# A change to a kernel

A Trainium2 kernel in raw Bass. Each change is traced through the code before it is run; then its result is given, and at the end why.

## The inputs

From the reference program:

~~~python
D_MODEL = 1024
BATCH = 1
SEQ = 256
DEPTH = 2
N_META = 16
GRID_W = 64
NORM_EPS = 1e-6
SC_WIDTH = D_MODEL // 2
SC_KERNEL = 3
GLA_HEADS = 4
GLA_DV = (D_MODEL // 2) // GLA_HEADS
GLA_DK = GLA_DV // 2
GLA_GATE_RANK = 16
GLA_GATE_TAU = 16.0
GLA_CHUNK = 64
MIX_SPLIT_SIZES = [SC_WIDTH] * 3 + [GLA_HEADS * GLA_DK] * 2 + [GLA_HEADS * GLA_DV] * 2 + [GLA_GATE_RANK] * 2
MIX_IN = sum(MIX_SPLIT_SIZES)
ATT_HEAD_DIM = 64
ATT_HEADS = D_MODEL // ATT_HEAD_DIM
ATT_KV_HEADS = 4
ATT_GROUP = ATT_HEADS // ATT_KV_HEADS
ATT_BLOCK = 128
ROPE_THETA = 10000.0
ATT_IN = ATT_HEADS * ATT_HEAD_DIM + 2 * ATT_KV_HEADS * ATT_HEAD_DIM
MOE_GROUPS = 4
MOE_EXPERTS_PER_GROUP = 8
N_EXPERTS = MOE_GROUPS * MOE_EXPERTS_PER_GROUP
MOE_TOP_K = 2
MOE_D_FF = 256
N_EVEN = (DEPTH + 1) // 2
N_ODD = DEPTH // 2
kernel_name = "hybrid_conv_gla_axialgqa_hmoe_encoder"
_drawn_inputs = setup_inputs
def setup_inputs(seed: int = 0) -> dict:
    key = jax.random.key(seed)
    ks = jax.random.split(key, 24)
    nrm = lambda k, shape, scale: jax.random.normal(k, shape, jnp.float32) * scale
    gain = lambda k, shape: 1.0 + 0.02 * jax.random.normal(k, shape, jnp.float32)
    D = D_MODEL
    return {
        "x": nrm(ks[0], (BATCH, SEQ, D), 1.0),
        "meta_tokens": nrm(ks[1], (N_META, D), 1.0),
        "norm_mix": gain(ks[2], (DEPTH, D)),
        "norm_ffn": gain(ks[3], (DEPTH, D)),
        "norm_final": gain(ks[4], (D,)),
        "sc_w_in": nrm(ks[5], (N_EVEN, D, MIX_IN), D ** -0.5),
        "sc_conv_w": nrm(ks[6], (N_EVEN, SC_KERNEL, SC_WIDTH), SC_KERNEL ** -0.5),
        "gla_w_gate_fwd": nrm(ks[7], (N_EVEN, GLA_GATE_RANK, GLA_HEADS * GLA_DK), GLA_GATE_RANK ** -0.5),
        "gla_b_gate_fwd": nrm(ks[8], (N_EVEN, GLA_HEADS * GLA_DK), 0.1),
        "gla_w_gate_bwd": nrm(ks[9], (N_EVEN, GLA_GATE_RANK, GLA_HEADS * GLA_DK), GLA_GATE_RANK ** -0.5),
        "gla_b_gate_bwd": nrm(ks[10], (N_EVEN, GLA_HEADS * GLA_DK), 0.1),
        "gla_norm_w": gain(ks[11], (N_EVEN, GLA_DV)),
        "sc_w_out": nrm(ks[12], (N_EVEN, SC_WIDTH + GLA_HEADS * GLA_DV, D), (SC_WIDTH + GLA_HEADS * GLA_DV) ** -0.5),
        "att_w_in": nrm(ks[13], (N_ODD, D, ATT_IN), D ** -0.5),
        "att_q_norm": gain(ks[14], (N_ODD, ATT_HEAD_DIM)),
        "att_k_norm": gain(ks[15], (N_ODD, ATT_HEAD_DIM)),
        "att_w_out": nrm(ks[16], (N_ODD, ATT_HEADS * ATT_HEAD_DIM, D), (ATT_HEADS * ATT_HEAD_DIM) ** -0.5),
        "moe_w_group": nrm(ks[17], (DEPTH, D, MOE_GROUPS), D ** -0.5),
        "moe_b_group": nrm(ks[18], (DEPTH, MOE_GROUPS), 0.01),
        "moe_w_expert": nrm(ks[19], (DEPTH, D, N_EXPERTS), D ** -0.5),
        "moe_b_expert": nrm(ks[20], (DEPTH, N_EXPERTS), 0.01),
        "moe_w_gate": nrm(ks[21], (DEPTH, N_EXPERTS, D, MOE_D_FF), D ** -0.5),
        "moe_w_up": nrm(ks[22], (DEPTH, N_EXPERTS, D, MOE_D_FF), D ** -0.5),
        "moe_w_down": nrm(ks[23], (DEPTH, N_EXPERTS, MOE_D_FF, D), MOE_D_FF ** -0.5),
    }
def setup_inputs(seed=0):
    import zlib
    import numpy as np
    out = dict(_drawn_inputs(seed))
    spreads = {}
    factors = {'norm_final': 2.876,
     'att_q_norm': 5.905,
     'att_k_norm': 8.0,
     'moe_b_group': 3.386,
     'moe_b_expert': 4.371}
    for name, (base, spread) in spreads.items():
        noise = np.random.default_rng([zlib.crc32(name.encode()), seed]).standard_normal(out[name].shape)
        drawn = base * np.exp(spread * noise) if base else spread * noise
        out[name] = __import__('jax').numpy.asarray(drawn.astype(out[name].dtype))
    for name, factor in factors.items():
        out[name] = (out[name] * factor).astype(out[name].dtype)
    return out
~~~

## The kernel

This version passes the check below. Parts that the changes do not touch are left out, as marked.

~~~python
import concourse.bass as bass
from concourse import mybir
from contextlib import ExitStack
def build_program(nc: bass.Bass, A: dict, out: bass.AP):
    f32 = mybir.dt.float32
    f32r = mybir.dt.float32r
    u32 = mybir.dt.uint32
    i32 = mybir.dt.int32
    ALU = mybir.AluOpType
    ACT = mybir.ActivationFunctionType
    X = mybir.AxisListType.X
    P = 128
# ... lines 13 to 18 left out
    HEADS, DV, DK, C = 4, 128, 64, 64
    RANK = A["gla_w_gate_fwd"].shape[1]
    QH, KVH, HD = 16, 4, 64
    G, EPG, F = 4, 8, 256
# ... lines 23 to 25 left out
    NORM_TILES = [[0, 1, 2], [0, 1, 2], [0, 1, 2], [1, 2], [1, 2]]
# ... lines 27 to 43 left out
    def used(it, kind, e, half=0):
# ... lines 45 to 53 left out
    PRIMED = 1
    ctx = ExitStack()
    with ctx:
# ... lines 57 to 59 left out
        def sem(name):
            if name not in made:
                made[name] = ctx.enter_context(nc.semaphore(name))
            return made[name]
# ... lines 64 to 75 left out
        stats = sb("stats", [P, 5, 4, 3])
# ... lines 77 to 86 left out
        n_iter = sb("n_iter", [P, 3], i32)
        junk = sb("junk", [P, DV])
# ... lines 89 to 123 left out
        before = consts[:, 640:768]
        ones = consts[:, 768:896]
        iota = consts[:, 896:1024]
        valid = consts[:, 1024:1027]
# ... lines 128 to 164 left out
        sel = carve(3, P)
# ... lines 166 to 175 left out
        onehot = carve(3, G)
        expg = carve(3, G)
        esel = carve(3, EPG)
        picked = carve(3, G, EPG)
        gates = carve(3, EPG)
        gtmp = carve(3, EPG)
        key = carve(1, 4)[:, 0, :]
        rstat = carve(12, 4)
        B = [ctx.enter_context(nc.psum_tensor(f"bank{i}", [P, W], f32)) for i in range(8)]
        def chain(eng, name):
            n = [0]
            def link(ins):
                n[0] += 1
                ins.then_inc(sem(name), 1)
                eng.wait_ge(sem(name), n[0])
            return link
        block = ctx.enter_context(nc.Block())
        def upto(n):
            return sum(len(t) for t in NORM_TILES[:n])
        def hnT_count(n):
            return sum(len(t) * (1 if i % 2 else 2) for i, t in enumerate(NORM_TILES[:n]))
# ... lines 197 to 205 left out
        def low_mix(eng, ops, l, u):
            n = mix_unit(l, 0, 0) + u
            slot = (MIX_SLOT0[l] + u) % RING
            eng.wait_ge(sem("mix_hi"), n + 1)
            ops.tensor_tensor(mix_lo[slot][:, :], raw[slot][:, :], mix_hi[u % MIX_BUFS][:, :].bitcast(f32), ALU.subtract)\
               .then_inc(sem("mix_lo"), 1)
        def wait_mix_read(eng, l, b):
            kind, count = MIX_READ[l][b]
            eng.wait_ge(sem("proj_ps"), PROJ[kind] + count)
        def scale_heads(link, ops, x, first, gn):
            n = x.shape[1]
            link(ops.tensor_tensor(x, x, hstat[:, 3, first:first + n].unsqueeze(2).to_broadcast([P, n, HD]), ALU.mult))
            link(ops.tensor_tensor(x, x, gn.unsqueeze(1).to_broadcast([P, n, HD]), ALU.mult))
        def rotate(link, ops, x, dst, t, tmp):
# ... lines 220 to 222 left out
            c = rope[:, 0, t, :].unsqueeze(1).to_broadcast([P, nh, 32])
            s = rope[:, 1, t, :].unsqueeze(1).to_broadcast([P, nh, 32])
            ops.tensor_tensor(ta[:, :, 0:32], x0, c, ALU.mult)
            ops.tensor_tensor(ta[:, :, 32:64], x1, s, ALU.mult)
            ops.tensor_tensor(tb[:, :, 0:32], x0, s, ALU.mult)
            link(ops.tensor_tensor(tb[:, :, 32:64], x1, c, ALU.mult))
            ops.tensor_tensor(dst[:, :, 0:HD:2], ta[:, :, 0:32], ta[:, :, 32:64], ALU.subtract)
            link(ops.tensor_tensor(dst[:, :, 1:HD:2], tb[:, :, 0:32], tb[:, :, 32:64], ALU.add))
        def subtract(eng, ops, l, it, j):
            eng.wait_ge(sem(f"w_hi{l}"), it * NU + j + 1)
# ... lines 233 to 236 left out
        def _(sp):
# ... lines 238 to 253 left out
            def unit(l, g, j):
                kind, e, half = UNITS[j]
                dst = raw[(MOE_SLOT0[l] + j) % RING]
                if kind == "gu":
                    gu = dst[:, :].rearrange("p (u c n) -> p u c n", u=2, c=4)
                    for u, name in enumerate(("moe_w_gate", "moe_w_up")):
                        src = A[name][l].rearrange("(g e) (p c) n -> g e p c n", g=G, c=KC)[bass.ds(g, 1), e, :, 4 * half:4 * half + 4, :]
                        sp.dma_start(gu[:, u], src.rearrange("g p c n -> p (g c) n")).then_inc(sem(f"raw{l}_{j % RING}"), 16)
                else:
                    src = A["moe_w_down"][l].rearrange("(g e) (p c) n -> g e p c n", g=G, c=2)[bass.ds(g, 1), e]
# ... lines 264 to 271 left out
            for l in range(2):
# ... lines 273 to 294 left out
                with sp.Fori(1, G) as g:
                    group(g, g, False)
                sp.wait_ge(sem("n_iter_ready"), l + 1)
                n_next = sp.value_load(n_iter[0:1, l:l + 1], min_val=G, max_val=3 * G)
                with sp.If(n_next > G):
                    with sp.Fori(G, n_next, G) as it0:
                        with sp.Fori(0, G) as g:
                            group(g, it0 + g, False)
                if l == 0:
                    before_last0 = sp.value_load(n_iter[0:1, 2:3], min_val=G - 1, max_val=3 * G - 1)
# ... lines 305 to 309 left out
        def _(pool):
# ... lines 311 to 332 left out
            for l in range(2):
                pool.dma_start(w_route[l][:, :, 0:G], A["moe_w_group"][l].rearrange("(p c) n -> p c n", c=KC)).then_inc(sem("route_in"), 16)
                pool.dma_start(w_route[l][:, :, G:36], A["moe_w_expert"][l].rearrange("(p c) n -> p c n", c=KC)).then_inc(sem("route_in"), 16)
                pool.dma_start(b_route[:, l, 0:G], A["moe_b_group"][l:l + 1, :].broadcast_to([P, G])).then_inc(sem("route_in"), 16)
                pool.dma_start(b_route[:, l, G:36], A["moe_b_expert"][l:l + 1, :].broadcast_to([P, 32])).then_inc(sem("route_in"), 16)
            for n in range(1, 5):
# ... lines 339 to 342 left out
                if n == 3:
# ... lines 344 to 346 left out
                    pool.wait_ge(sem("head_rstd"), 5)
                    scale_heads(link, nc.gpsimd, qs[:, 2:4].rearrange("p i h d -> p (i h) d"), 32, qk_gain[:, 0, :])
                    for i in range(2):
                        rotate(link, nc.gpsimd, qs[:, 2 + i], qs[:, 2 + i], 1 + i, rot_pool)
                    pool.sem_inc(sem("pool_step"), 1)
                    low_mix(pool, nc.gpsimd, 1, 8)
                    low_mix(pool, nc.gpsimd, 1, 9)
                if n in (2, 4):
                    l = n // 2 - 1
                    pool.wait_ge(sem("n_iter_ready"), l + 1)
                    n_it = pool.value_load(n_iter[0:1, l:l + 1], min_val=G, max_val=3 * G)
# ... lines 358 to 382 stand in the diff
                act.wait_ge(sem("norm_var"), n + 1)
                nc.scalar.activation(stats[:, n, 2, :], stats[:, n, 1, :], ACT.Sqrt).then_inc(sem("norm_std"), 1)
            def transposes_out(n):
                for i, t in enumerate(NORM_TILES[n]):
                    m = TILE_N[t]
                    for half in range(1 if n % 2 else 2):
                        act.wait_ge(sem("hnT_ps"), 2 * (upto(n) + i) + half + 1)
                        dst = hnT if n % 2 else hnT_hi
                        nc.scalar.activation(dst[:, 4 * half:4 * half + 4, TILE_AT[t]:TILE_AT[t] + m],
                                             B[half][:, :].rearrange("p (c n) -> p c n", c=4)[:, :, 0:m], ACT.Copy).then_inc(sem("hnT_act"), 1)
            def round_mix(l, b, half):
# ... lines 394 to 404 left out
            norm(0)
# ... lines 406 to 444 left out
            for m in range(4):
# ... lines 446 to 448 left out
                act.wait_ge(sem("clear"), 2)
# ... lines 450 to 467 left out
            for i, t in enumerate((1, 2, 0)):
                n = TILE_N[t]
                act.wait_ge(sem("o_ps"), i + 1)
                for hd in range(HEADS):
                    src = B[[6, 0, 6][i] + hd % 2][0:n, (hd // 2) * DV:(hd // 2 + 1) * DV]
                    nc.scalar.activation(junk[0:n, :], src, ACT.Square,
                                         accum_out=oss[0:n, i, 0, hd:hd + 1]).then_inc(sem("o_ss"), 1)
                    act.wait_ge(sem("o_ss"), 4 * i + hd + 1)
                act.wait_ge(sem("o_var"), i + 1)
                nc.scalar.activation(oss[0:n, i, 2, :], oss[0:n, i, 1, :], ACT.Sqrt).then_inc(sem("o_std"), 1)
                act.wait_ge(sem("ybT_ps"), i + 1)
                nc.scalar.activation(hnT_hi[:, 4:8, TILE_AT[t]:TILE_AT[t] + n],
                                     B[[6, 0, 6][i]][:, :].rearrange("p (c n) -> p c n", c=4)[:, :, 0:n], ACT.Copy).then_inc(sem("feat_hi"), 1)
            round_mix(0, 7, 1)
            def moe(l):
# ... lines 483 to 501 stand in the diff
                    y_out(l, it, nadd)
                    todo = BUFS
                    for e in range(EPG):
                        while todo < NU and todo - BUFS <= AT["gu", e, 1]:
                            if todo - BUFS == AT["gu", e, 0] and e >= 2:
                                heT_high(l, it, e - 2)
                            round_weights(l, it, todo)
                            todo += 1
                        act.wait_ge(sem(f"w_used{l}"), used(it, "gu", e, 1))
                        if e < 2:
                            act.wait_ge(sem(f"he_ready{l}"), PRIMED + it * EPG)
                        else:
                            act.wait_ge(sem(f"he_ready{l}"), PRIMED + it * EPG + e - 1)
                        nc.scalar.activation(act_g[:, e % 2, :], B[2 + e % 2][:, 0:F], ACT.Silu).then_inc(sem(f"silu{l}"), 1)
                    for half in range(2):
                        if half == 0:
                            with act.If(n_it > it + 1):
                                round_weights(l, it + 1, 0)
                        heT_high(l, it, EPG - 2 + half)
                        if half == 0:
                            with act.If(n_it > it + 1):
# ... lines 523 to 528 stand in the diff
                                     ACT.Copy).then_inc(sem(f"x_hi{l}"), 1)
            def y_out(l, s, nadd):
                act.wait_ge(sem(f"w_used{l}"), s * NU + BUFS)
                act.wait_ge(sem(f"sc_ps{l}"), PRIMED + s * nadd)
                nc.scalar.activation(ysum[:, 0:W], B[5][:, :], ACT.Copy).then_inc(sem(f"y_act{l}"), 1)
            def round_weights(l, it, j):
                count, per = raw_count(j)
                act.wait_ge(sem(f"raw{l}_{j % RING}"), it * per + count)
                act.wait_ge(sem(f"w_used{l}"), it * NU + j + 1)
                nc.scalar.activation(w_hi[j % BUFS][:, :], raw[(MOE_SLOT0[l] + j) % RING][:, :], ACT.Copy).then_inc(sem(f"w_hi{l}"), 1)
            def heT_high(l, it, e):
                act.wait_ge(sem(f"heT_ps{l}"), it * EPG + e + 1)
                if e >= 2:
                    act.wait_ge(sem(f"w_used{l}"), used(it, "d", e - 2))
                else:
# ... lines 544 to 551 stand in the diff
            round_mix(1, 1, 0)
            def head_root(nth, lo, hi):
                act.wait_ge(sem("head_var"), nth)
                nc.scalar.activation(hstat[:, 2, lo:hi], hstat[:, 1, lo:hi], ACT.Sqrt).then_inc(sem("head_std"), 1)
            def q_raw(n, i):
                act.wait_ge(sem("proj_ps"), PROJ[("q1", "q2")[n]] + i + 1)
                qb = B[[5, 6, 0, 7][2 * n + i]][:, :].rearrange("p (h d) -> p h d", h=8)
                nc.scalar.activation(qsq[:, n, 8 * i:8 * i + 8, :], qb, ACT.Square).then_inc(sem("q_raw"), 1)
                nc.scalar.activation(qs[:, 2 * n + i], qb, ACT.Copy).then_inc(sem("q_raw"), 1)
            def kv_raw(t):
                act.wait_ge(sem("proj_ps"), PROJ["kv"] + t + 1)
                kb = B[2 + t][:, 0:256].rearrange("p (h d) -> p h d", h=KVH)
# ... lines 564 to 609 left out
            q_raw(1, 1)
            for u in range(16):
                if 0 < u < 15:
                    exps(u + 1)
                pT_out(u)
                if u:
                    oT_high(u - 1)
                if u == 0:
                    head_root(5, 32, 48)
                if u == 8:
                    round_mix(1, 4, 0)
                if u == 6:
# ... lines 622 to 629 stand in the diff
            def norm(n):
                tiles = NORM_TILES[n]
                dve.wait_ge(sem("norm_ss"), upto(n + 1))
                nc.vector.tensor_scalar(stats[:, n, 1, :], stats[:, n, 0, :], 1.0 / D, EPS, ALU.mult, ALU.add).then_inc(sem("norm_var"), 1)
                dve.wait_ge(sem("norm_std"), n + 1)
                link(nc.vector.reciprocal(stats[:, n, 3, :], stats[:, n, 2, :]))
                if n:
                    dve.wait_ge(sem("gain_in"), 16 * n)
                else:
                    dve.wait_ge(sem("gain0_in"), 16)
                for t in tiles:
                    m = TILE_N[t]
                    nc.vector.scalar_tensor_tensor(hn[0:m, t, :], h[0:m, t, :], stats[0:m, n, 3, t:t + 1], gain[0:m, :],
                                                   ALU.mult, ALU.mult).then_inc(sem("hn_ready"), 1)
            def transposes_out(n):
                for i, t in enumerate(NORM_TILES[n]):
# ... lines 646 to 657 left out
            nc.vector.memset(stats[:, :, :, :].rearrange("p a b c -> p (a b c)"), 1.0).then_inc(sem("clear"), 1)
            nc.vector.memset(z[:, :, :].rearrange("p a b -> p (a b)"), 0.0).then_inc(sem("clear"), 1)
            norm(0)
            dve.wait_ge(sem("w_g_in"), 16)
            link(nc.vector.tensor_copy(w_g_hi[:, :, :], w_g_in[:, :, :]))
            nc.vector.tensor_tensor(w_g_lo[:, :, :], w_g_in[:, :, :], w_g_hi[:, :, :].bitcast(f32), ALU.subtract).then_inc(sem("clear"), 1)
# ... lines 664 to 668 left out
            for t in range(3):
                n = TILE_N[t]
                dve.wait_ge(sem("la_ln"), t + 1)
                link(nc.vector.tensor_scalar(la[0:n, t, :], B[t][0:n, :], 0.0, 1.0 / TAU, ALU.min, ALU.mult))
                nc.vector.scalar_tensor_tensor(la[0:n, t, :], la_tmp2[0:n, 0:W], -1.0 / TAU, la[0:n, t, :], ALU.mult, ALU.add).then_inc(sem("la_ready"), 1)
            dve.wait_ge(sem("gla_params_in"), 128)
            for t in range(3):
# ... lines 676 to 678 left out
                nc.vector.tensor_tensor(r4, r4, gla_gain[0:n, :].unsqueeze(1).to_broadcast([n, HEADS, DV]), ALU.mult).then_inc(sem("rs_ready"), 1)
# ... lines 680 to 686 left out
            for d in range(2):
                nc.vector.tensor_tensor(E[:, 2 * d:2 * d + 2, :], E[:, 2 * d:2 * d + 2, :], qT[:, :, :], ALU.mult).then_inc(sem("qk_dec"), 1)
                nc.vector.tensor_tensor(Ei[:, 2 * d:2 * d + 2, :], Ei[:, 2 * d:2 * d + 2, :], kT[:, :, :], ALU.mult).then_inc(sem("qk_dec"), 1)
            for t in range(3):
                n = TILE_N[t]
                dve.wait_ge(sem("kend_exp"), t + 1)
                for d in range(2):
                    ke = kend[0:n, t, 256 * d:256 * d + 256]
                    nc.vector.tensor_tensor(ke, ke, ktok[0:n, t, :], ALU.mult).then_inc(sem("kend"), 1)
            for m in range(4):
# ... lines 697 to 699 left out
                nc.vector.tensor_tensor(zz, B[6 + m % 2][:, 0:T], zz, ALU.mult).then_inc(sem("z_ready"), 1)
            dve.wait_ge(sem("z_ready"), 4)
            dve.wait_ge(sem("gla_params_in"), 128)
            for tap in range(3):
                for m in range(4):
                    src = z[:, m, tap:tap + T]
                    if tap == 0:
                        last = nc.vector.tensor_scalar(conv[:, m, :], src, conv_w[:, 0, m:m + 1], None, ALU.mult)
                    else:
                        last = nc.vector.scalar_tensor_tensor(conv[:, m, :], src, conv_w[:, tap, m:m + 1], conv[:, m, :],
                                                       ALU.mult, ALU.add)
                link(last)
            for m in range(4):
                dve.wait_ge(sem("proj_ps"), PROJ["ab"] + m + 1)
                nc.vector.tensor_tensor(ya[:, m, :], B[6 + m % 2][:, 0:T], conv[:, m, :], ALU.mult).then_inc(sem("ya_ready"), 1)
            for k in range(8):
# ... lines 716 to 720 left out
                for m in range(2):
                    for hh in range(2):
# ... lines 723 to 727 left out
                        else:
                            nc.vector.scalar_tensor_tensor(new, state[rows, 4 * d + i - 1, m, :], decay[rows, 2 * d + m, j:j + 1], got,
                                                           ALU.mult, ALU.add).then_inc(sem("state"), 1)
            def mask_scores(i, t):
                n = TILE_N[t]
                for hd in range(HEADS):
# ... lines 734 to 736 left out
                    nc.vector.tensor_tensor(masked[0:n, hd, :].rearrange("p (d c) -> p d c", d=2)[:, :, 0:n],
                                            B[2 + hd][0:n, 0:256].rearrange("p (d c) -> p d c", d=2)[:, :, 0:n],
                                            fwd_bwd[0:n, :].rearrange("p (d c) -> p d c", d=2)[:, :, 0:n], ALU.mult).then_inc(sem("masked"), 1)
            def head_norm(i, t):
                n = TILE_N[t]
                dve.wait_ge(sem("o_ss"), 4 * i + 4)
                nc.vector.tensor_scalar(oss[0:n, i, 1, :], oss[0:n, i, 0, :], 1.0 / DV, EPS, ALU.mult, ALU.add).then_inc(sem("o_var"), 1)
# ... lines 744 to 746 left out
                for hd in range(HEADS):
                    src = B[[6, 0, 6][i] + hd % 2][0:n, (hd // 2) * DV:(hd // 2 + 1) * DV]
                    nc.vector.scalar_tensor_tensor(yb[0:n, t, hd * DV:(hd + 1) * DV], src, oss[0:n, i, 3, hd:hd + 1],
                                                   rs[0:n, t, hd * DV:(hd + 1) * DV], ALU.mult, ALU.mult).then_inc(sem("yb_ready"), 1)
# ... lines 751 to 765 left out
            for half in range(2):
                for t in range(3):
                    n = TILE_N[t]
                    k = 3 * half + t
                    dve.wait_ge(sem("proj_ps"), PROJ["out0"] + k + 1)
                    hh = h[0:n, t, half * W:(half + 1) * W]
                    nc.vector.tensor_tensor(hh, B[[2, 3, 4, 5, 0, 1][k]][0:n, :], hh, ALU.add).then_inc(sem("h_mixed0"), 1)
            def moe(l):
                n = 1 + 2 * l
                tiles = NORM_TILES[n]
                a, b = tiles[0], tiles[-1] + 1
                NT = b - a
# ... lines 778 to 783 stand in the diff
                nc.vector.tensor_copy(logitsT[0:36, TILE_AT[a]:T], B[7][0:36, TILE_AT[a]:T]).then_inc(sem("logitsT"), 1)
                dve.wait_ge(sem("logits_ps"), l + 1)
                link(nc.vector.tensor_tensor(logits[:, a:b, :], B[6][:, 0:108].rearrange("p (t n) -> p t n", t=3)[:, a:b, :],
                                             b_route[:, l, :].unsqueeze(1).to_broadcast([P, NT, 36]), ALU.add))
                link(nc.vector.tensor_copy(padded[:, a:b, 0:G], logits[:, a:b, 0:G]))
                for t in tiles:
                    link(nc.vector.max(top_g[:, t, :], padded[:, t, :]))
                nc.vector.tensor_tensor(expg[:, a:b, :], logits[:, a:b, 0:G], top_g[:, a:b, 0:1].to_broadcast([P, NT, G]),
                                        ALU.subtract).then_inc(sem("gl_shift"), 1)
                for t in tiles:
                    link(nc.vector.max_index(idx_g[:, t, :], top_g[:, t, :], padded[:, t, :]))
                gidx = rstat[:, 0, a:b]
                link(nc.vector.tensor_copy(gidx.unsqueeze(2), idx_g[:, a:b, 0:1]))
                link(nc.vector.tensor_tensor(onehot[:, a:b, :], iota[:, 0:G].unsqueeze(1).to_broadcast([P, NT, G]),
                                             gidx.unsqueeze(2).to_broadcast([P, NT, G]), ALU.is_equal))
# ... lines 799 to 804 stand in the diff
                for t in tiles:
                    link(nc.vector.max(top_e[:, t, :], esel[:, t, :]))
                nc.vector.tensor_tensor(rstat[:, 3, a:b].unsqueeze(2), top_e[:, a:b, 1:2], top_e[:, a:b, 0:1],
                                        ALU.subtract).then_inc(sem("top_diff"), 1)
                for t in tiles:
                    link(nc.vector.max_index(idx_e[:, t, :], top_e[:, t, :], esel[:, t, :]))
                link(nc.vector.tensor_copy(rstat[:, 1:3, a:b], idx_e[:, a:b, 0:2].rearrange("p t k -> p k t")))
                dve.wait_ge(sem("gl_exp"), l + 1)
                link(nc.vector.tensor_reduce(rstat[:, 5, a:b], expg[:, a:b, :], X, ALU.add))
                link(nc.vector.reciprocal(rstat[:, 5, a:b], rstat[:, 5, a:b]))
                dve.wait_ge(sem("top_exp"), l + 1)
                link(nc.vector.tensor_scalar(rstat[:, 6, a:b], rstat[:, 4, a:b], 1.0, None, ALU.add))
                link(nc.vector.reciprocal(rstat[:, 6, a:b], rstat[:, 6, a:b]))
                link(nc.vector.tensor_tensor(rstat[:, 6, a:b], rstat[:, 6, a:b], rstat[:, 5, a:b], ALU.mult))
                link(nc.vector.tensor_tensor(rstat[:, 7, a:b], rstat[:, 6, a:b], rstat[:, 4, a:b], ALU.mult))
                iota8 = iota[:, 0:EPG].unsqueeze(1).to_broadcast([P, NT, EPG])
                for k, dst in ((0, gates), (1, gtmp)):
# ... lines 822 to 830 stand in the diff
                link(nc.vector.tensor_tensor(rstat[:, 9, 1:2], rstat[:, 9, 1:2], rstat[:, 9, 2:3], ALU.add))
# ... lines 832 to 855 stand in the diff
                    nc.vector.tensor_tensor(x_lo[:, part, :], B[half][:, :].rearrange("p (c n) -> p c n", c=4),
                                            x_hi[:, part, :].bitcast(f32), ALU.subtract).then_inc(sem(f"x_lo{l}"), 1)
                def slot_gates_out(it):
                    dve.wait_ge(sem(f"gates_ps{l}"), it + 1)
                    nc.vector.tensor_copy(slot_gates[:, :], B[7][:, 0:EPG]).then_inc(sem(f"slot_gates{l}"), 1)
                def y_out(s):
                    dve.wait_ge(sem(f"w_used{l}"), s * NU + BUFS)
                    dve.wait_ge(sem(f"sc_ps{l}"), PRIMED + s * nadd)
                    nc.vector.tensor_copy(ysum[:, W:D], B[6][:, :]).then_inc(sem(f"y_dve{l}"), 1)
                def add_tokens(s, half):
                    for i, t in enumerate(tiles):
                        k = half * NT + i
                        n = TILE_N[t]
                        dve.wait_ge(sem(f"sc_ps{l}"), PRIMED + s * nadd + k + 1)
# ... lines 870 to 879 stand in the diff
                    lower_weights(l, it, 2)
                    y_out(it)
                    dve.wait_ge(sem(f"slot_gates{l}"), it + 1)
                    todo = BUFS
                    for e in range(EPG):
                        while todo < NU and todo - BUFS <= AT["gu", e, 1]:
                            if todo - BUFS == AT["gu", e, 0] and e >= 2:
                                heT_low(l, it, e - 2)
                            todo = lower_weights(l, it, todo)
                        dve.wait_ge(sem(f"silu{l}"), it * EPG + e + 1)
                        if e >= 2:
                            dve.wait_ge(sem(f"heT_ps{l}"), it * EPG + e - 1)
                        nc.vector.scalar_tensor_tensor(he[:, e % 2, :], act_g[:, e % 2, :], slot_gates[:, e:e + 1], B[2 + e % 2][:, F:2 * F],
                                                       ALU.mult, ALU.mult).then_inc(sem(f"he_ready{l}"), 1)
# ... lines 894 to 898 left out
                        if e == 5:
                            select(it + 1)
                    with dve.If(n_it > it + 1):
                        lower_weights(l, it + 1, 0)
                    heT_low(l, it, EPG - 2)
                    with dve.If(n_it > it + 1):
                        lower_weights(l, it + 1, 1)
                    x_low(it + 1, 0)
                    heT_low(l, it, EPG - 1)
                    x_low(it + 1, 1)
                    dve.wait_ge(sem(f"he_ready{l}"), PRIMED + it * EPG + EPG)
                    slot_gates_out(it + 1)
                y_out(n_it)
                add_tokens(n_it, 0)
                add_tokens(n_it, 1)
                dve.wait_ge(sem(f"h_added{l}"), PRIMED + n_it * nadd + nadd)
                dve.sem_inc(sem("h_moe"), 1)
            def lower_weights(l, it, j):
                if j not in POOL_UNITS:
                    subtract(dve, nc.vector, l, it, j)
                return j + 1
            def heT_low(l, it, e):
                dve.wait_ge(sem(f"heT_hi{l}"), it * EPG + e + 1)
                nc.vector.tensor_tensor(heT_lo[:, e % 2, :, :], B[4][:, 0:2 * P].rearrange("p (c n) -> p c n", c=2),
                                        heT_hi[:, e % 2, :, :].bitcast(f32), ALU.subtract).then_inc(sem(f"heT{l}"), 1)
            moe(0)
            norm(2)
            transposes_out(2)
            dve.wait_ge(sem("att_params_in"), 48)
            link(nc.vector.tensor_scalar(qk_gain[:, 0, :], qk_gain[:, 0, :], HD ** -0.5, None, ALU.mult))
            def head_var(sq, first):
                at = slice(first, first + sq.shape[1])
                link(nc.vector.tensor_reduce(hstat[:, 0, at], sq, X, ALU.add))
                nc.vector.tensor_scalar(hstat[:, 1, at], hstat[:, 0, at], 1.0 / HD, EPS, ALU.mult, ALU.add).then_inc(sem("head_var"), 1)
# ... lines 933 to 941 left out
            for i in range(2):
                rotate(link, nc.vector, qs[:, i], qs[:, i], 1 + i, rot_dve)
                dve.sem_inc(sem("rotated"), 1)
# ... lines 945 to 951 left out
            def maxima(u):
                for o in range(2):
                    dve.wait_ge(sem("s_ps"), 2 * u + o + 1)
                    nc.vector.tensor_reduce(att_max[:, 2 * u + o:2 * u + o + 1], B[2 * (u % 2) + o][:, 0:T], X, ALU.max, negate=True).then_inc(sem("s_max"), 1)
            def normalise(u):
                dve.wait_ge(sem("p_exp"), 2 * u + 2)
                link(nc.vector.reciprocal(att_rcp[:, 2 * u:2 * u + 2], att_sum[:, 2 * u:2 * u + 2]))
                for o in range(2):
                    pr = probs[:, 2 * (u % 2) + o, :]
                    nc.vector.tensor_scalar(pr, pr, att_rcp[:, 2 * u + o:2 * u + o + 1], None, ALU.mult).then_inc(sem("p_ready"), 1)
# ... lines 962 to 988 left out
            for half in range(2):
                for i in range(2):
# ... lines 991 to 993 left out
                    nc.vector.tensor_tensor(hh, B[k][:, :], hh, ALU.add).then_inc(sem("h_mixed1"), 1)
            moe(1)
            norm(4)
        @block.tensor
        def _(pe):
            mm = nc.tensor.matmul
            def transposes(n):
                for i, t in enumerate(NORM_TILES[n]):
# ... lines 1002 to 1032 left out
            pe.wait_ge(sem("clear"), 3)
# ... lines 1034 to 1173 left out
            def moe(l):
                n = 1 + 2 * l
                tiles = NORM_TILES[n]
                a, b = tiles[0], tiles[-1] + 1
                NT = b - a
# ... lines 1179 to 1183 left out
                for c in range(KC):
                    last = mm(B[7][0:36, TILE_AT[a]:T], w_route[l][:, c, :], hnT[:, c, TILE_AT[a]:T], start=(c == 0), stop=(c == KC - 1))
                last.then_inc(sem("logitsT_ps"), 1)
                pe.wait_ge(sem("logitsT"), l + 1)
                for t in tiles:
                    last = nc.tensor.transpose(B[6][:, 36 * t:36 * t + 36], logitsT[0:36, TILE_AT[t]:TILE_AT[t] + P], ident[0:36, 0:36])
                last.then_inc(sem("logits_ps"), 1)
                pe.wait_ge(sem("onehot"), l + 1)
                for t in tiles:
                    for s in range(a, t + 1):
                        mm(B[7][:, 4 * t:4 * t + 4], before if s == t else ones, onehot[:, s, :], start=(s == a), stop=(s == t))
# ... lines 1195 to 1203 stand in the diff
                    pe.wait_ge(sem(f"{name}{l}"), it * per + count)
                def gate_up(it, e):
                    if e < 2:
                        pe.wait_ge(sem(f"he_ready{l}"), PRIMED + it * EPG)
                    else:
                        pe.wait_ge(sem(f"he_ready{l}"), PRIMED + it * EPG + e - 1)
                    for half in range(2):
                        j = AT["gu", e, half]
                        wait_split(it, j)
                        if e == 0:
                            pe.wait_ge(sem(f"x_lo{l}"), 2 * it + half + 1)
# ... lines 1215 to 1220 left out
                def he_transposes(it, e):
                    pe.wait_ge(sem(f"he_ready{l}"), PRIMED + it * EPG + e + 1)
                    pe.wait_ge(sem(f"heT{l}"), PRIMED + it * EPG + e)
# ... lines 1224 to 1226 left out
                def down(it, e):
                    pe.wait_ge(sem(f"heT{l}"), PRIMED + it * EPG + e + 1)
# ... lines 1229 to 1240 left out
                def gather(it, half):
                    pe.wait_ge(sem(f"sel{l}"), it + 1)
                    pe.wait_ge(sem(f"h_added{l}"), PRIMED + it * nadd)
                    for c in range(4):
                        for t in tiles:
                            m = TILE_N[t]
                            last = mm(B[half][:, c * P:(c + 1) * P], hn[0:m, t, 4 * half + c:D:KC], sel[0:m, t, :],
                                      start=(t == a), stop=(t == b - 1))
                    last.then_inc(sem(f"x_ps{l}"), 1)
                def gather_gates(it):
                    pe.wait_ge(sem(f"selT{l}"), it + 1)
                    for t in tiles:
                        m = TILE_N[t]
                        last = mm(B[7][:, 0:EPG], sel[0:m, t, :], gates[0:m, t, :], start=(t == a), stop=(t == b - 1))
                    last.then_inc(sem(f"gates_ps{l}"), 1)
                def transpose_selection(it):
                    pe.wait_ge(sem(f"slot_gates{l}"), it + 1)
                    for t in tiles[::-1]:
                        m = TILE_N[t]
                        last = nc.tensor.transpose(B[7][:, 64 + TILE_AT[t]:64 + TILE_AT[t] + m], sel[0:m, t, :], ident[0:m, 0:m])
                    last.then_inc(sem(f"selT_ps{l}"), 1)
                def scatter(s, half):
                    pe.wait_ge(sem(f"selT{l}"), s + 1)
                    pe.wait_ge(sem(f"x_lo{l}"), 2 * s + 2)
                    pe.wait_ge(sem(f"{('y_act', 'y_dve')[half]}{l}"), s + 1)
                    for i, t in enumerate(tiles):
                        k = half * NT + i
                        m = TILE_N[t]
                        if k >= 2:
                            pe.wait_ge(sem(f"h_added{l}"), PRIMED + s * nadd + k - 1)
                        mm(B[k % 2][0:m, :], selT[:, TILE_AT[t]:TILE_AT[t] + m], ysum[:, half * W:(half + 1) * W],
                           start=True, stop=True).then_inc(sem(f"sc_ps{l}"), 1)
# ... lines 1273 to 1278 stand in the diff
                    gate_up(it, 1)
                    for e in range(EPG):
                        he_transposes(it, e)
                        if e < 2:
                            scatter(it, e)
                        if e == 2:
                            transpose_selection(it)
                        if e >= EPG - 2:
                            gather(it + 1, e - (EPG - 2))
                        if e == EPG - 1:
                            gather_gates(it + 1)
# ... lines 1290 to 1292 left out
                scatter(n_it, 0)
                scatter(n_it, 1)
            moe(0)
# ... lines 1296 to 1377 left out
            moe(1)
# ... lines 1379 to 1382 left out
def _constants():
# ... lines 1384 to 1386 left out
    valid = np.ones((128, 3))
    valid[16:, 0] = 0
    parts = [s == c, same & (s <= c), same & (s > c), same & (s >= c), same & (s < c), s < c, s >= 0 * c, c + 0 * s, valid]
# ... lines 1390 to 1413 left out
~~~

## The check

Each version is built for the chip and then run in the instruction-level simulator with its race detector on. The run must end, and the outputs must be finite and agree with the reference within bounds. A version can fail by a data race, a semaphore race, a deadlock, NaN or inf, wrong values, a read of memory that it has not written, or a refusal by the build. The simulator fills memory that was never written with NaN and refuses most reads of bytes that still belong to an earlier tile.

## Change 1, to the kernel above

~~~diff
--- before.py
+++ after.py
@@ -358,25 +358,26 @@
                     with pool.Fori(0, n_it) as it:
                         for j in POOL_UNITS:
                             subtract(pool, nc.gpsimd, l, it, j)
-        def wait_h(eng, n):
+        def wait_h(eng, n, i, steps):
+            tiles = len(NORM_TILES[n - 1]) if n else 3
             if n == 0:
                 eng.wait_ge(sem("h_in"), 48)
             elif n in (1, 3):
-                eng.wait_ge(sem(f"h_mixed{n // 2}"), [6, 4][n // 2])
+                eng.wait_ge(sem(f"h_mixed{n // 2}"), [3, 2][n // 2] + i + 1)
             else:
-                eng.wait_ge(sem("h_moe"), n // 2)
+                eng.wait_ge(sem(f"h_added{n // 2 - 1}"), PRIMED + steps * 2 * tiles + tiles + i + 1)
         def wait_hnT(eng, n):
             eng.wait_ge(sem("hnT_act"), hnT_count(n + 1))
             eng.wait_ge(sem("hnT_dve"), hnT_count(n + 1))
         @block.scalar
         def _(act):
             link = chain(act, "act_chain")
-            def norm(n):
+            def norm(n, steps=None):
                 tiles = NORM_TILES[n]
+                act.wait_ge(sem("clear"), 1)
+                link(nc.scalar.activation(junk[:, 0:3], stats[:, n, 1, :], ACT.Sqrt))
                 for i, t in enumerate(tiles):
-                    wait_h(act, n)
-                    if i == 0:
-                        act.wait_ge(sem("clear"), 1)
+                    wait_h(act, n, i, steps)
                     m = TILE_N[t]
                     nc.scalar.activation(hn[0:m, t, :], h[0:m, t, :], ACT.Square,
                                          accum_out=stats[0:m, n, 0, t:t + 1]).then_inc(sem("norm_ss"), 1)
@@ -483,19 +484,19 @@
                 n = 1 + 2 * l
                 norm(n)
                 transposes_out(n)
+                round_weights(l, 0, 0)
                 act.wait_ge(sem("gl_shift"), l + 1)
                 tiles = NORM_TILES[n]
                 a, b = tiles[0], tiles[-1] + 1
                 nc.scalar.activation(expg[:, a:b, :], expg[:, a:b, :], ACT.Exp).then_inc(sem("gl_exp"), 1)
+                round_weights(l, 0, 1)
+                x_high(l, 0, 0)
                 act.wait_ge(sem("top_diff"), l + 1)
                 nc.scalar.activation(rstat[:, 4, a:b], rstat[:, 3, a:b], ACT.Exp).then_inc(sem("top_exp"), 1)
-                round_weights(l, 0, 0)
-                round_weights(l, 0, 1)
+                x_high(l, 0, 1)
                 act.wait_ge(sem("n_iter_ready"), l + 1)
                 n_it = act.value_load(n_iter[0:1, l:l + 1], min_val=G, max_val=3 * G)
                 nadd = 2 * len(tiles)
-                for half in range(2):
-                    x_high(l, 0, half)
                 with act.Fori(0, n_it) as it:
                     round_weights(l, it, 2)
                     round_weights(l, it, 3)
@@ -523,6 +524,7 @@
                                 round_weights(l, it + 1, 1)
                         x_high(l, it + 1, half)
                 y_out(l, n_it, nadd)
+                return n_it
             def x_high(l, it, half):
                 act.wait_ge(sem(f"x_ps{l}"), 2 * it + half + 1)
                 nc.scalar.activation(x_hi[:, 4 * half:4 * half + 4, :], B[half][:, :].rearrange("p (c n) -> p c n", c=4),
@@ -544,8 +546,8 @@
                     act.wait_ge(sem(f"w_used{l}"), it * NU + BUFS)
                 nc.scalar.activation(heT_hi[:, e % 2, :, :], B[4][:, 0:2 * P].rearrange("p (c n) -> p c n", c=2), ACT.Copy)\
                     .then_inc(sem(f"heT_hi{l}"), 1)
-            moe(0)
-            norm(2)
+            steps = moe(0)
+            norm(2, steps)
             round_mix(1, 0, 0)
             transposes_out(2)
             round_mix(1, 0, 1)
@@ -622,8 +624,8 @@
                     qT_out(1)
             oT_high(15)
             round_mix(1, 4, 1)
-            moe(1)
-            norm(4)
+            steps = moe(1)
+            norm(4, steps)
         @block.vector
         def _(dve):
             link = chain(dve, "dve_chain")
@@ -778,6 +780,12 @@
                 norm(n)
                 transposes_out(n)
                 nc.vector.memset(selT[:, TILE_AT[a]:T], 0.0).then_inc(sem(f"selT{l}"), 1)
+                def select(it):
+                    dve.wait_ge(sem(f"key{l}"), it + 1)
+                    nc.vector.tensor_tensor(sel[:, a:b, :], iota.unsqueeze(1).to_broadcast([P, NT, P]),
+                                            key[:, a:b].unsqueeze(2).to_broadcast([P, NT, P]), ALU.is_equal).then_inc(sem(f"sel{l}"), 1)
+                    dve.wait_ge(sem(f"sel{l}"), it + 1)
+                    nc.vector.tensor_scalar(key[:, a:b], key[:, a:b], -float(P), None, ALU.add).then_inc(sem(f"key{l}"), 1)
                 dve.wait_ge(sem("route_in"), 128)
                 link(nc.vector.memset(padded[:, :, :].rearrange("p a b -> p (a b)"), -3.0e38))
                 dve.wait_ge(sem("logitsT_ps"), l + 1)
@@ -799,6 +807,20 @@
                 nc.vector.tensor_tensor(onehot[:, a:b, :], onehot[:, a:b, :], valid[:, a:b].unsqueeze(2).to_broadcast([P, NT, G]),
                                         ALU.mult).then_inc(sem("onehot"), 1)
                 dve.wait_ge(sem("onehot"), l + 1)
+                dve.wait_ge(sem("rank_ps"), l + 1)
+                link(nc.vector.tensor_tensor(gtmp[:, a:b, 0:G], B[7][:, 0:12].rearrange("p (t g) -> p t g", t=3)[:, a:b, :], onehot[:, a:b, :], ALU.mult))
+                link(nc.vector.tensor_reduce(rstat[:, 8, a:b], gtmp[:, a:b, 0:G], X, ALU.add))
+                link(nc.vector.tensor_scalar(rstat[:, 10, a:b], rstat[:, 8, a:b], float(P), float((G - 1) * P), ALU.is_ge, ALU.mult))
+                link(nc.vector.tensor_scalar(rstat[:, 11, a:b], rstat[:, 8, a:b], float(2 * P), float((G - 1) * P), ALU.is_ge, ALU.mult))
+                link(nc.vector.tensor_tensor(rstat[:, 10, a:b], rstat[:, 10, a:b], rstat[:, 11, a:b], ALU.add))
+                link(nc.vector.tensor_tensor(rstat[:, 10, a:b], rstat[:, 10, a:b], rstat[:, 8, a:b], ALU.add))
+                link(nc.vector.scalar_tensor_tensor(key[:, a:b], gidx, float(P), rstat[:, 10, a:b], ALU.mult, ALU.add))
+                link(nc.vector.scalar_tensor_tensor(key[:, a:b], key[:, a:b], 1.0, valid[:, a:b], ALU.add, ALU.mult))
+                nc.vector.tensor_scalar(key[:, a:b], key[:, a:b], -1.0, None, ALU.add).then_inc(sem(f"key{l}"), 1)
+                for name in ("he_ready", "h_added", "heT"):
+                    dve.sem_inc(sem(f"{name}{l}"), PRIMED)
+                select(0)
+                lower_weights(l, 0, 0)
                 link(nc.vector.tensor_tensor(picked[:, a:b, :, :], logits[:, a:b, G:36].rearrange("p t (g e) -> p t g e", g=G),
                                              onehot[:, a:b, :].unsqueeze(3).to_broadcast([P, NT, G, EPG]), ALU.mult))
                 link(nc.vector.tensor_reduce(esel[:, a:b, :], picked[:, a:b, :, :].rearrange("p t g e -> p t e g"), X, ALU.add))
@@ -822,9 +844,6 @@
                     link(nc.vector.tensor_tensor(dst[:, a:b, :], iota8, rstat[:, 1 + k, a:b].unsqueeze(2).to_broadcast([P, NT, EPG]), ALU.is_equal))
                     link(nc.vector.tensor_tensor(dst[:, a:b, :], dst[:, a:b, :], rstat[:, 6 + k, a:b].unsqueeze(2).to_broadcast([P, NT, EPG]), ALU.mult))
                 nc.vector.tensor_tensor(gates[:, a:b, :], gates[:, a:b, :], gtmp[:, a:b, :], ALU.add).then_inc(sem("gates"), 1)
-                dve.wait_ge(sem("rank_ps"), l + 1)
-                link(nc.vector.tensor_tensor(expg[:, a:b, :], B[7][:, 0:12].rearrange("p (t g) -> p t g", t=3)[:, a:b, :], onehot[:, a:b, :], ALU.mult))
-                link(nc.vector.tensor_reduce(rstat[:, 8, a:b], expg[:, a:b, :], X, ALU.add))
                 link(nc.vector.tensor_reduce(rstat[:, 9, 0:1], B[7][:, 16:20], X, ALU.max))
                 link(nc.vector.tensor_scalar(rstat[:, 9, 1:2], rstat[:, 9, 0:1], float(P), float(G), ALU.is_gt, ALU.mult))
                 link(nc.vector.tensor_scalar(rstat[:, 9, 2:3], rstat[:, 9, 0:1], float(2 * P), float(G), ALU.is_gt, ALU.mult))
@@ -832,24 +851,9 @@
                 if l == 0:
                     link(nc.vector.tensor_scalar(n_iter[:, 2:3], rstat[:, 9, 1:2], float(G - 1), None, ALU.add))
                 nc.vector.tensor_scalar(n_iter[:, l:l + 1], rstat[:, 9, 1:2], float(G), None, ALU.add).then_inc(sem("n_iter_ready"), 1)
-                link(nc.vector.tensor_scalar(rstat[:, 10, a:b], rstat[:, 8, a:b], float(P), float((G - 1) * P), ALU.is_ge, ALU.mult))
-                link(nc.vector.tensor_scalar(rstat[:, 11, a:b], rstat[:, 8, a:b], float(2 * P), float((G - 1) * P), ALU.is_ge, ALU.mult))
-                link(nc.vector.tensor_tensor(rstat[:, 10, a:b], rstat[:, 10, a:b], rstat[:, 11, a:b], ALU.add))
-                link(nc.vector.tensor_tensor(rstat[:, 10, a:b], rstat[:, 10, a:b], rstat[:, 8, a:b], ALU.add))
-                link(nc.vector.scalar_tensor_tensor(key[:, a:b], gidx, float(P), rstat[:, 10, a:b], ALU.mult, ALU.add))
-                link(nc.vector.scalar_tensor_tensor(key[:, a:b], key[:, a:b], 1.0, valid[:, a:b], ALU.add, ALU.mult))
-                nc.vector.tensor_scalar(key[:, a:b], key[:, a:b], -1.0, None, ALU.add).then_inc(sem(f"key{l}"), 1)
                 dve.wait_ge(sem("n_iter_ready"), l + 1)
                 n_it = dve.value_load(n_iter[0:1, l:l + 1], min_val=G, max_val=3 * G)
                 nadd = 2 * NT
-                for name in ("he_ready", "h_added", "heT"):
-                    dve.sem_inc(sem(f"{name}{l}"), PRIMED)
-                def select(it):
-                    dve.wait_ge(sem(f"key{l}"), it + 1)
-                    nc.vector.tensor_tensor(sel[:, a:b, :], iota.unsqueeze(1).to_broadcast([P, NT, P]),
-                                            key[:, a:b].unsqueeze(2).to_broadcast([P, NT, P]), ALU.is_equal).then_inc(sem(f"sel{l}"), 1)
-                    dve.wait_ge(sem(f"sel{l}"), it + 1)
-                    nc.vector.tensor_scalar(key[:, a:b], key[:, a:b], -float(P), None, ALU.add).then_inc(sem(f"key{l}"), 1)
                 def x_low(it, half):
                     dve.wait_ge(sem(f"x_hi{l}"), 2 * it + half + 1)
                     part = slice(4 * half, 4 * half + 4)
@@ -870,10 +874,8 @@
                         dve.wait_ge(sem(f"h_added{l}"), PRIMED + s * nadd)
                         hh = h[0:n, t, half * W:(half + 1) * W]
                         nc.vector.tensor_tensor(hh, B[k % 2][0:n, :], hh, ALU.add).then_inc(sem(f"h_added{l}"), 1)
-                select(0)
-                lower_weights(l, 0, 0)
+                x_low(0, 0)
                 lower_weights(l, 0, 1)
-                x_low(0, 0)
                 x_low(0, 1)
                 slot_gates_out(0)
                 with dve.Fori(0, n_it) as it:
@@ -1195,9 +1197,6 @@
                 for s in tiles:
                     last = mm(B[7][:, 16:20], ones, onehot[:, s, :], start=(s == a), stop=(s == b - 1))
                 last.then_inc(sem("rank_ps"), 1)
-                pe.wait_ge(sem("gates"), l + 1)
-                pe.wait_ge(sem("n_iter_ready"), l + 1)
-                n_it = pe.value_load(n_iter[0:1, l:l + 1], min_val=G, max_val=3 * G)
                 nadd = 2 * NT
                 def wait_split(it, j):
                     name, count, per = low_done(j)
@@ -1273,6 +1272,9 @@
                 pe.sem_inc(sem(f"sc_ps{l}"), PRIMED)
                 gather(0, 0)
                 gather(0, 1)
+                pe.wait_ge(sem("gates"), l + 1)
+                pe.wait_ge(sem("n_iter_ready"), l + 1)
+                n_it = pe.value_load(n_iter[0:1, l:l + 1], min_val=G, max_val=3 * G)
                 gather_gates(0)
                 with pe.Fori(0, n_it) as it:
                     gate_up(it, 0)
~~~

### Trace

1. Hunks in order.
 - `wait_h`: new arguments `i, steps`; per-tile thresholds on `h_mixed0/1`, and `h_added0/1` in place of `h_moe`.
 - Act `norm`: waits `clear`, then a linked Sqrt from `stats[:, n, 1, :]` into `junk[:, 0:3]`; the h wait is per tile.
 - Act `moe`: `round_weights(l,0,0)`, `round_weights(l,0,1)`, `x_high(l,0,0)` and `x_high(l,0,1)` move earlier (`w_hi[0..1]`, `x_hi`, banks 0 and 1); `moe` returns `n_it`, used by `norm(2)` and `norm(4)`.
 - DVE `moe`: `select`, rank, key, priming, `select(0)` and `lower_weights(l,0,0)` move ahead of `picked`; the rank temporary changes from `expg` to `gtmp[..., 0:G]`; `x_low(0,0)` comes before `lower_weights(l,0,1)`.
 - PE `moe`: the `gates` and `n_iter_ready` waits and `value_load` move behind `gather(0,0)` and `gather(0,1)`.

2. `h_mixed` thresholds. DVE adds run with half outer and t inner, one increment each. For l=0, half 1 of tile t is k = 3+t, which raises the count to 4+t. The act wait is 3+i+1 = 4, 5, 6 with t = i. For l=1, the loops are 2 by 2, so half 1 of tile i gives 3+i; the wait is 2+i+1 = 3, 4. The final values equal the old 6 and 4. The half 0 write of the same tile is an earlier DVE instruction, and the Trainium skill gives the DVE queue as strict FIFO, so the half 1 count covers it.

3. `h_added` thresholds. Priming gives 1, and each `add_tokens(s, half)` adds NT. The passes are s = 0..n_it, so the end value is 1 + n_it*nadd + nadd, which is the value DVE itself waits for. Half 1 of tile i in the last pass reaches 1 + n_it*2NT + NT + i + 1. For n=2, `tiles` = len(NORM_TILES[1]) = 3; with n_it = 4 the waits are 29, 30, 31, and 31 is the total 1+24+6. For n=4, `tiles` = 2; with n_it = 4 they are 20 and 21, and the total is 1+16+4 = 21. Tile lists of `norm(2)` and `moe(0)` are both [0,1,2], and those of `norm(4)` and `moe(1)` both [1,2]. Only DVE increments this semaphore in the printed lines. `steps` is the act register value already used after the loop in `y_out(l, n_it, nadd)`.

4. Does act's Square overwrite `hn` while PE still reads it? The last reads are `gather(n_it, 0/1)`, which PE issues before `scatter(n_it, 0)`. Act's own `x_high(l, it + 1, half)` in the last trip waited `x_ps` at 2*n_it+2, attached to the last gather matmul. Closed before `norm(2)` starts. DVE may still be adding to h tile 1 while act reads tile 0, which are different bytes of h.

5. The Sqrt warm-up. `stats` is set to 1.0 in all its bytes by the memset that gives `clear`, the first of DVE's increments of it, so the operand is written. DVE overwrites `stats[:, n, 1, :]` only after `norm_ss` reaches `upto(n+1)`; act issues those Squares after the link wait on the warm-up has passed. Each n has its own row, so none is read after a later rewrite. `junk` was last written by the o_ss Squares, each followed by an act wait on `o_ss`. `link` waits too. The operand is [128, 3] in and out, legal SBUF for act. Closed.

6. Other callers of `wait_h` under the old signature? DVE `norm` does not call it; the left-out lines cannot be read and nothing printed suggests one.

7. Act's early work and circular waits. Act in `moe`: `round_weights(l,0,0)` waits raw data and `w_used >= 1`. The priming of `w_used` is in left-out lines. Any place in PE's `moe` before the loop needs at most `logitsT`, `onehot` and, now, `sel` in front of the gathers. DVE reaches `onehot` through `gl_shift` and `max_index` without act; the first DVE item that needs act is `lower_weights(l,0,0)`, through `w_hi >= 1`, and it comes after `select(0)`. So PE can pass `onehot`, the rank matmuls and both gathers regardless. No cycle here.

8. Next stretch. Act: `gl_shift`, exp, `round_weights(l,0,1)` (`w_used >= 2`), `x_high(l,0,0)` waits `x_ps >= 1`. PE `gather(0,0)` needs `sel >= 1` and `h_added >= 1`; DVE does the `sem_inc` loop and `select(0)` before `picked`. Then DVE gives `top_diff`, act gives `top_exp`, then waits `x_ps >= 2`, which PE also gives without `gates`. DVE goes on to `gates` and `n_iter_ready`; PE loads `n_it` and gathers the gates; DVE `x_low(0,0)` needs `x_hi >= 1`, already given before `top_exp`; `lower_weights(l,0,1)` needs `w_hi >= 2`, likewise; `slot_gates_out(0)` needs `gates_ps >= 1`. All met.

9. Bank 7. DVE's read of `B[7][:, 0:12]` and its late read of `B[7][:, 16:20]` are both ahead of `n_iter_ready`. The next PE write there is `gather_gates(0)`, now behind `pe.wait_ge(sem("n_iter_ready"), l + 1)`. The gathers in between write banks 0 and 1 only. Could those hit a reader? The `transposes_out` copies of banks 0 and 1 feed `hnT`, which the logits matmuls consume first, and the adds of `h_mixed` precede `norm`. DVE's banks 6 and 7 reads are elsewhere. Closed. `gates` is read by `gather_gates(0)` after the moved `gates` wait.

10. Early priming. `he_ready`, `heT` and `h_added` rise by a sequencer `sem_inc`, which the Trainium skill says is no completion signal for engine work in front. What is in flight is the unwaited key `tensor_scalar`, which touches only `key`. PE reads `sel`, guarded by the increment on the writer itself. For `he_ready` and `heT`, banks 2 to 4 were last read before this layer's `norm`. Gate-up and down are also behind the moved PE waits. Each semaphore has the priming first and DVE increments later, so sums are unchanged.

11. The `expg` to `gtmp` move. Act may be exponentiating `expg` in place when DVE computes the rank; the new temporary avoids it, and `expg` is next touched by DVE after `gl_exp`. `gtmp` is [3, 8], so 0:4 fits; the write is linked, the reduce linked, and the later `gates` loop rewrites it whole. `rstat` rows 8, 10, 11 are not used by the lines between (rows 1 to 7 and 9 are). `gidx` is row 0, linked before `onehot`. `key` therefore has the same value. `select(0)` waits `key >= 1`; its second instruction makes it 2, which `select(1)` wants.

12. Early writes of `w_hi[0]`, the low half, `x_hi` and `sel`. For l=1, act's `y_out(0, n_it)` waited `w_used0` at n_it*NU+BUFS, so PE is done with the old weights, and DVE waited the last `gates_ps0`, so the old `sel` reads are over. Within a layer the mixing matmuls ended before `h_mixed` completed. Whether any of these share bytes with a routing buffer depends on the left-out allocation lines; nothing printed shows it.

13. Neighbours on DVE. `select` and `lower_weights` leave only unlinked writes of `key` and the low weights; `picked` reads `logits` and `onehot`, both waited on. `lower_weights` is defined before `moe(0)` is called, and `select` before its first use.

14. Weighing. No step ended in a fault. The riskiest new access is act's Square on `hn` and h in `norm(2)` while DVE still adds other tiles; it is closed by the threshold `PRIMED + steps * 2 * tiles + tiles + i + 1` together with the `x_ps` wait of the last `x_high`. The remaining doubt lies in left-out lines: the place of the `w_used` priming and the memory layout. The forecast is that the version passes.

Verdict before the run: it passes the check (chance of passing: 88 in 100).

### Result

The version passed the check.

## Why change 1 passed

A near version deadlocked:

~~~text
DeadlockException: Deadlock detected!
simulate(): machine quiescent with 55 timeline(s) still parked — deadlock:
  core 0 I-100: parked on SemWait { wait: SyncWait { sync_type: semaphore, id: 120, ant_name: Some("lo_dve0"), wait_mode: sem_ge_imm, wait_value: Some(2), wait_reg: None }, receive_overhead_ns: 0 }
  core 0 I-1138: parked on SemWait { wait: SyncWait { sync_type: semaphore, id: 122, ant_name: Some("n_iter_ready"), wait_mode: sem_ge_imm, wait_value: Some(1), wait_reg: None }, receive_overhead_ns: 8 }
[cut]
~~~

From that version to this one:

~~~diff
--- before.py
+++ after.py
@@ -818,4 +818,6 @@
                 link(nc.vector.scalar_tensor_tensor(key[:, a:b], key[:, a:b], 1.0, valid[:, a:b], ALU.add, ALU.mult))
                 nc.vector.tensor_scalar(key[:, a:b], key[:, a:b], -1.0, None, ALU.add).then_inc(sem(f"key{l}"), 1)
+                for name in ("he_ready", "h_added", "heT"):
+                    dve.sem_inc(sem(f"{name}{l}"), PRIMED)
                 select(0)
                 lower_weights(l, 0, 0)
@@ -853,6 +855,4 @@
                 n_it = dve.value_load(n_iter[0:1, l:l + 1], min_val=G, max_val=3 * G)
                 nadd = 2 * NT
-                for name in ("he_ready", "h_added", "heT"):
-                    dve.sem_inc(sem(f"{name}{l}"), PRIMED)
                 def x_low(it, half):
                     dve.wait_ge(sem(f"x_hi{l}"), 2 * it + half + 1)
~~~

The fragile place is the first gather. The change puts act's `x_high(l, 0, 0)`, which waits `x_ps` at 1, ahead of the exp that gives `top_exp`. That `x_ps` comes from `gather(0, 0)`, and the gather waits `h_added` at `PRIMED + it * nadd`, which is 1 for it = 0. The first increment must therefore come from DVE before DVE waits for `top_exp`. The `sem_inc` loop before `select(0)` supplies it.

In the near version that loop stood after the wait on `n_iter_ready` and the `value_load`. The printed code then closes a cycle: PE waits for `h_added`, act for `x_ps`, DVE for `top_exp`, and DVE reaches neither `n_iter_ready` nor the priming. The message fits: one instruction is parked on `n_iter_ready` at 1 and another on `lo_dve0` at 2, a value likely due from the later `lower_weights(l, 0, 1)`. The list is cut and does not show the waits on `h_added`, `x_ps` or `top_exp`, so the exact pairs are likely. The rule, from the code, is that an increment must not stand behind a wait that depends on it.

Priming early stays safe for the gather's data, because the gather also waits `sel` at 1, attached to the instruction that writes `sel`.

On a chip. No chip run of this version is shown, and a pass in the simulator leaves that open.

The trace in hindsight. The forecast was right. Step 8 decided it, placing the `sem_inc` loop before `picked` and so before `top_exp`; step 10 checked the early priming.

Step 5 is false in "`junk` was last written by the o_ss Squares": `norm(0)` runs before those Squares, and before `norm(2)` the printed last write is the warm-up of `norm(1)`.

Step 7 is false in "needs at most `logitsT`, `onehot` and, now, `sel`": the gather also waits `h_added` at 1. It is also false in "the first DVE item that needs act": DVE's `norm(n)` inside `moe` already waits `norm_ss` and `norm_std`.

Steps 6, 7, 12 and 14 leaned on left-out lines; the pass settles the `w_used` priming and layout doubts for this simulated run only.

To carry over. When an engine's wait is moved ahead of work that another engine needs, follow it back through every semaphore of the producer, initial priming included, and check that each first increment is issued before the incrementing engine waits on that work.
